# A change to a kernel

A Trainium2 kernel in raw Bass. Each change is traced through the code before it is run; then its result is given, and at the end why.

## The inputs

From the reference program:

~~~python
D_MODEL = 1024
BATCH = 1
SEQ = 256
DEPTH = 2
HEAD_DIM = 64
DIL_GROUPS = ((128, 1), (512, 4), (2048, 16))
HEADS_PER_DIL_GROUP = 4
N_HEADS_A = HEADS_PER_DIL_GROUP * len(DIL_GROUPS)
N_HEADS_B = 6
N_HEADS_C = 6
N_HEADS = N_HEADS_A + N_HEADS_B + N_HEADS_C
MIX_WIDTH = N_HEADS * HEAD_DIM
WIDTH_A = HEADS_PER_DIL_GROUP * HEAD_DIM
WIDTH_B = N_HEADS_B * HEAD_DIM
WIDTH_C = N_HEADS_C * HEAD_DIM
ROPE_DIM = HEAD_DIM // 4
ROPE_THETA = 500000.0
MOBA_BLOCK = 256
MOBA_TOPK = 3
MOBA_QCHUNK = 32
SB_QBLOCK = 128
D_FF = 4 * D_MODEL
N_BRANCHES = 3
NORM_EPS = 1e-6
IN_COLS = 3 * MIX_WIDTH + N_BRANCHES * D_MODEL
GRID_W = 64
CTX_LEN = 256
MIX_WIDTH_2 = D_MODEL
GROUP_WIDTH = MIX_WIDTH_2 // 2
N_Q_HEADS = GROUP_WIDTH // HEAD_DIM
N_KV_HEADS = N_Q_HEADS // 4
KV_WIDTH = N_KV_HEADS * HEAD_DIM
HYENA_WIDTH = GROUP_WIDTH
HYENA_ORDER = 2
HYENA_SHORT_CONV = 3
HYENA_EMB = 33
HYENA_HIDDEN = 64
HYENA_DECAY_TARGET = 1e-2
HYENA_SHORT_DECAY_PCT = 0.3
Q_BLOCK = 128
def setup_inputs(seed=0):
    out = dict(first_inputs(seed))
    for name, value in second_inputs(seed + 1).items():
        if name != "x":
            out[name + "_2"] = value
    return out
def setup_inputs(seed=0):
    import zlib
    import numpy as np
    out = dict(_drawn_inputs(seed))
    spreads = {}
    factors = {'glob_q_norm_2': 8.0,
     'glob_k_norm_2': 8.0,
     'hy_conv_b_2': 2.932,
     'win_q_norm_2': 8.0,
     'win_k_norm_2': 8.0,
     'win_sink_2': 8.0,
     'nat_q_norm_2': 8.0,
     'nat_k_norm_2': 8.0,
     'nat_rpb_2': 36.111}
    for name, (base, spread) in spreads.items():
        noise = np.random.default_rng([zlib.crc32(name.encode()), seed]).standard_normal(out[name].shape)
        drawn = base * np.exp(spread * noise) if base else spread * noise
        out[name] = jnp.asarray(drawn.astype(out[name].dtype))
    for name, factor in factors.items():
        out[name] = (out[name] * factor).astype(out[name].dtype)
    return out
~~~

## The kernel

This version passes the check below. Parts that the changes do not touch are left out, as marked.

~~~python
import math
from contextlib import ExitStack
import numpy as np
import concourse.bass as bass
from concourse import mybir
F32 = mybir.dt.float32
F32R = mybir.dt.float32r
ACT = mybir.ActivationFunctionType
ALU = mybir.AluOpType
AX_X = mybir.AxisListType.X
P = 128
SEQ = 256
D = 1024
KD = D // P
TILES = SEQ // P
DH = 64
# ... lines 17 to 29 left out
T4 = (SEQ + CTX) // P
N4 = T4 * P
QH = 8
KVH = 2
GW = QH * DH
# ... lines 35 to 38 left out
NA_ROWS, NA_COLS, GRID_W = 8, 16, 64
ROWS = SEQ // GRID_W
# ... lines 41 to 49 left out
BANKS = 8
ANY_BANK = tuple(range(BANKS))
ATTENTION_BANKS = (0, 1, 2, 3, 4)
GATE_BANKS = (5, 6, 7)
# ... lines 54 to 135 left out
class Signal:
# ... lines 137 to 142 left out
    def by(self, *key):
        self.count += 1
        assert self.value[key] == self.count, (self.sem, key)
# ... lines 146 to 149 left out
    def __call__(self, instruction, signal=None):
# ... lines 151 to 157 left out
def two_blocks(nc, A, C, out):
    ctx = ExitStack()
    with ctx:
# ... lines 161 to 192 left out
        arena = sb("arena", [P, arena_cols])
# ... lines 194 to 198 left out
        rel_rows = nc.dram_tensor("rel_rows", (GRID_W, QH * REL_R, GRID_W), F32, kind="Internal").ap()
# ... lines 200 to 212 left out
        S = carve(at, 2, 768)
# ... lines 214 to 249 left out
        q2 = carve(at, T4, GW)
        kv2 = carve(at, T4, 2 * KVH * DH)
        k2d = carve([at[0]], T4, KVH, 2 * DH)
        qT2 = carve(at, 2, QH // 2, N4, of=hidden_r, start=qkv_at)
# ... lines 254 to 259 left out
        kT2 = carve([at[0]], 2, KVH, N4, of=keys_r, start=at[0])
# ... lines 261 to 303 left out
        nq = carve(at, TILES, GW)
        kv3 = carve(at, T4, 2 * KVH * DH)
        k3d = carve(at, T4, KVH, 2 * DH)
        nk_at = at[0]
        nk = carve(at, T4, GW)
# ... lines 309 to 311 left out
        assert at[0] == 19 * D and nk_at == 15 * D
        wqT = in_hidden(19 * D, QH // 2, SEQ), in_hidden(14 * D, QH // 2, SEQ)
        wkT = in_acts(base + 6144, KVH, N4), in_acts(base + 7168, KVH, N4)
        nkT = in_acts(base + 4096, QH // 2, N4), in_hidden(20 * D, QH // 2, N4)
        nqT = in_hidden(22 * D, QH // 2, SEQ), in_hidden(23 * D, QH // 2, SEQ)
# ... lines 317 to 321 left out
        rel_bias = carve(at, TILES, QH, SEQ)
# ... lines 323 to 325 left out
        o3T = carve([wq_at], QH // 2, SEQ)
        y3T = carve([nk_at], QH // 2, SEQ)
# ... lines 328 to 341 left out
        high_taken = sem("high_taken")
# ... lines 343 to 414 left out
        gate_exponent = Signal(sem("gate_exponent"), gates_of)
        up_ready = Signal(sem("up_ready"), [(l, m) for l in range(LAYERS) for m in range(16)])
        low_ready = Signal(sem("low_ready"), [("o2",), ("y",), ("y3",)])
# ... lines 418 to 424 stand in the diff
        uses = [0] * BANKS
        opened = [-1] * BANKS
        HALVES = half_list()
        half_at = {k: n for n, k in enumerate(HALVES)}
        loads_of = [2 if k[0] == "out" or by_features(k) else 1 for k in HALVES]
        quarters = [k + (q,) for k in HALVES if k[0] != "ada" for q in range(2)]
        quarter_at = {k: n for n, k in enumerate(quarters)}
        last_use = {}
        half_used = {}
        ended_in = {}
        logged_by = {}
        high_done = {}
        position = {}
        def bank(*key):
            return banks[number[key][0]]
        def filled(*key):
            b, n = number[key]
            return bank_filled[b], n + 1
        def emptied(*key):
            b, n = number[key]
            return bank_emptied[b], n + 1
# ... lines 446 to 475 left out
        def _(pe):
            mm, tr = nc.tensor.matmul, nc.tensor.transpose
            counts = {"used": 0, "order": 0}
            def open_bank(*key, among=ANY_BANK):
                b = min(among, key=lambda x: opened[x])
                number[key] = (b, uses[b])
                if uses[b]:
                    pe.wait_ge(bank_emptied[b], uses[b])
                uses[b] += 1
                opened[b] = max(opened) + 1
                return banks[b]
# ... lines 487 to 494 left out
            def end_quarter(key, ins, *group):
                n = quarter_at[key]
                if group:
                    last_use[n] = filled(*group)
# ... lines 499 to 511 left out
            def norm_transposes(n, scales, x0, tiles, per_bank):
                pe.wait_ge(*scales_ready.at(n))
                for b in range(KD // per_bank):
                    o = open_bank("hT", n, b)
                    for kk in range(per_bank):
                        k = b * per_bank + kk
                        for t in range(tiles):
                            c = (kk * tiles + t) * P
                            ins = mm(o[:, c:c + P], X[:, x0 + t, k * P:(k + 1) * P], scales[:, t, 0:P], start=True, stop=True)
                    close_bank(ins, "hT", n, b)
            def x_transposes(n, banks_of, *added):
                for group in added:
                    pe.wait_ge(*emptied(*group))
                for b in banks_of:
                    o = open_bank("hT", n, b)
# ... lines 527 to 532 left out
            def tokens_by_features(slab, name, acts, tiles, width=512, among=ANY_BANK, ready=None, during=None):
                group = (name,) + slab[1:]
                o = {}
                for k in range(KD):
# ... lines 537 to 543 left out
                    for t in tiles:
                        if k == 0:
                            o[t] = open_bank(*group, t, among=among)
                        ins = product(o[t][:, 0:width], acts(k, t), (wh[:, k % 2, :], wl[:, k % 2, :]), k == 0, k == KD - 1)
                        if k == KD - 1:
                            close_bank(ins, *group, t)
# ... lines 550 to 554 left out
            def run(steps):
                for _ in steps:
                    pass
# ... lines 558 to 599 left out
            for l in range(LAYERS):
# ... lines 601 to 716 left out
                for u in range(len(U) + 2):
# ... lines 718 to 725 left out
                    ended_in[(l, u)] = ended_in[(l, "at")]
                for u in range(len(U)):
                    pe.wait_ge(*emptied("o", l, u))
                for b in range(4):
                    o = open_bank("oT", l, b)
# ... lines 731 to 736 left out
                def turn_merged(c):
                    pe.wait_ge(*merged_ready.at(l, c))
                    for b in range(2 * c, 2 * c + 2):
                        o = open_bank("mT", l, b)
# ... lines 741 to 750 left out
                for c in range(2):
                    for k in range(KD):
# ... lines 753 to 755 left out
                        elif k == 5:
# ... lines 757 to 760 left out
                        for t in range(TILES):
                            group = ("y", l, c, t, br)
                            first, end = k == kinds_k[br][0], k == kinds_k[br][-1]
                            if first:
                                open_bank(*group)
                            ins = product(bank(*group)[:, :], tiles_of(oT)(k, t), (wh[:, k % 2, :], wl[:, k % 2, :]), first, end)
                            if end:
                                close_bank(ins, *group)
                        if k % 2:
                            end_quarter(key, ins, *(group if end else ()))
# ... lines 771 to 779 left out
                for m in range(16):
# ... lines 781 to 784 left out
                    o = open_bank("up", l, m)
# ... lines 786 to 796 left out
                for c in range(2):
                    for t in range(TILES):
                        open_bank("down", l, t, c)
                    for k in range(FF // P):
# ... lines 801 to 811 left out
                        for t in range(TILES):
                            group = ("down", l, t, c)
                            ins = product(bank(*group)[:, :], tiles_of(uT)(k, t), (wh[:, k % 2, :], wl[:, k % 2, :]), k == 0, k == FF // P - 1)
                            if k == FF // P - 1:
                                close_bank(ins, *group)
                        if k % 2:
                            end_quarter(key, ins, *(group if k == FF // P - 1 else ()))
            def gate_rows(l, sequences):
                pe.wait_ge(*ada_ready.at(l))
                for s in range(sequences):
                    for c in range(2):
                        o = open_bank("gateB", l, s, c)
# ... lines 824 to 831 left out
            def project2(l, j, tiles):
                run(tokens_by_features(("in2", l, j), "in2", layer_rows(l), tiles, width=IN2[j][1] - IN2[j][0]))
            def feature_groups(l, j, n):
                for c in range(4):
                    group, key = ("in2f", l, 4 * (j - 2) + c), ("in2", l, j, c // 2, c % 2)
                    o = open_bank(*group, among=GATE_BANKS[:2] if l else GATE_BANKS)
                    wh, wl = (w.rearrange("p (k n) -> p k n", k=KD) for w in split(*key))
                    rows = hT3x if l else hT2
                    for k in range(KD):
                        ins = product(o[:, 0:n], (wh[:, k, :], wl[:, k, :]), (rows[:, 0, k, 0:n], rows[:, 1, k, 0:n]),
                                      k == 0, k == KD - 1)
                        if k == KD - 1:
                            close_bank(ins, *group)
# ... lines 845 to 863 stand in the diff
                    u = 2 * i
                    kind, h, t = U[u]
                    first = SEQ if kind == "G" and t >= TILES else 0
                    if kind == "G":
                        if t == 0:
                            pe.wait_ge(*emptied("heads", 0, 1, h // 4))
                            pe.wait_ge(*emptied("heads", 0, 0, h // 2))
                    elif u == 0 or U[u - 1][0] != kind:
                        for j, n in {"W": ((0, 2), (1, 2)), "N": ((2, 2), (3, 4))}[kind]:
                            for b in range(n):
                                pe.wait_ge(*emptied("heads", 1, j, b))
                    o = [open_bank("s", 2 + l, u + side, among=ATTENTION_BANKS) for side in range(2)]
                    for n, (qp, kp) in enumerate(((0, 0), (1, 0), (0, 1))):
                        for side in range(2):
                            rows = slice(DH * side, DH * (side + 1))
                            if kind == "G":
                                q, k = qT2[:, qp], kT2[:, kp, h // 4]
                            elif kind == "W":
# ... lines 882 to 891 left out
                def second(u):
                    pe.wait_ge(*probs_at(2 + l, u))
                    o = open_bank("p", 2 + l, u, 0, among=ATTENTION_BANKS)
                    for n, _ in enumerate(blocks_of(u)):
                        ins = tr(o[:, n * P:(n + 1) * P], S4[:, u % 4, n * P:(n + 1) * P], ident[:, :])
                    close_bank(ins, "p", 2 + l, u, 0)
                def values(i):
# ... lines 899 to 906 left out
                    o = open_bank("o", 2 + l, i, among=ATTENTION_BANKS)
                    blocks = blocks_of(u)
                    for n, b in enumerate(blocks):
                        for side in range(2):
                            h = U[u + side][1]
                            if kind == "G":
                                v = kv2[:, b, (KVH + h // 4) * DH:(KVH + h // 4 + 1) * DH]
                            elif kind == "W":
                                v = kv3[:, b, (KVH + h // 4) * DH:(KVH + h // 4 + 1) * DH]
# ... lines 916 to 922 left out
                for i in range(PAIRS + 1):
                    ended_in[(2 + l, "at")] = []
                    if i < PAIRS:
                        scores(i)
# ... lines 927 to 935 stand in the diff
                    ended_in[(2 + l, i)] = ended_in[(2 + l, "at")]
            def out2(l, tiles, first, second, ready=None):
                acts = lambda k, t: tiles_of(first)(k, t) if k < 4 else tiles_of(second)(k - 4, t)
                for c in range(2):
                    run(tokens_by_features(("out2", l, c), "out2", acts, tiles, ready=None if c else ready))
            def part_of_tiles(slab, name, acts, tiles, ready=None, during=None):
                for k in range(KD):
# ... lines 943 to 949 left out
                    for t in tiles:
                        group = (name,) + slab[1:] + (t,)
                        if k == 0:
                            open_bank(*group)
                        ins = product(bank(*group)[:, :], acts(k, t), (wh[:, k % 2, :], wl[:, k % 2, :]), k == 0, k == KD - 1)
                        if k == KD - 1:
                            close_bank(ins, *group)
                    if k % 2 and tiles[0] == 0:
                        end_quarter(key, ins, *(group if k == KD - 1 else ()))
            def project_first(tiles, during=None):
                n = 7 if tiles[0] else 5
                part_of_tiles(("in2", 0, 0), "in2", layer_rows(0), tiles, ready=lambda k: emptied("hT", n, k // 2), during=during)
# ... lines 962 to 970 left out
            assert ada_turned[0] == ADA_GROUPS
            project2(0, 1, range(T4))
            def fill0():
                for j in range(2, 7):
                    yield from feature_groups(0, j, N4)
            filler = fill0()
# ... lines 977 to 984 stand in the diff
                    for t in range(TILES):
                        o = open_bank("tap", od, d, t)
                        ins = mm(o[:, :], hidden[1][:, t * P:(t + 1) * P], w3[2 * od + d], start=True, stop=True)
                        close_bank(ins, "tap", od, d, t)
            def energy_product(od):
                pe.wait_ge(*taps_squared.at(od))
                o = open_bank("energy", od)
# ... lines 992 to 994 left out
            def filter_spectra(od):
                pe.wait_ge(*taps_mixed.at(od))
                sums_of = (taps_sums[od], all_taps[od][:, 1])
                for m in range(2):
                    for which in range(2):
                        o = open_bank("spec", od, m, which)
# ... lines 1001 to 1003 left out
                o = open_bank("nyq", od)
# ... lines 1005 to 1007 left out
            def turn_hyena(chunks):
                for c in chunks:
                    o = open_bank("zg", c)
# ... lines 1011 to 1029 left out
            for od in range(2):
                for s in range(2):
# ... lines 1032 to 1034 left out
                    for m in range(2):
                        for which in range(2):
                            o = open_bank("zf", od, s, m, which)
# ... lines 1038 to 1044 left out
                    for ss in inverse_now:
                        pe.wait_ge(*spectrum_ready.at(od, ss))
                        if od == 0:
                            for t in range(TILES):
                                o = open_bank("z1", ss, t)
# ... lines 1050 to 1053 left out
                        else:
                            for c2 in range(2):
                                o = open_bank("y2", ss, c2)
# ... lines 1057 to 1081 left out
            turn_heads(1, 1, lambda c, t: k3d[:, t, c, :], KVH, T4, 1)
            def turn_window_queries(k):
                if k == 4:
                    turn_heads(1, 0, lambda c, t: wq[:, t, c * P:(c + 1) * P], 4, TILES, 2)
# ... lines 1086 to 1092 left out
        def _(act):
# ... lines 1094 to 1098 left out
            def norm_guess(n, tiles, xn, added=None, x0=0):
                for t in range(tiles):
# ... lines 1101 to 1105 left out
                rsqrt_from_sums(n, tiles, x0)
            def rsqrt_from_sums(n, tiles, x0):
                cols = slice(x0, x0 + tiles)
# ... lines 1109 to 1123 left out
            def round_weights(n):
                src, high, _ = raw_quarter(n)
# ... lines 1126 to 1138 left out
            def take_high(ins, *key):
                taken[0] += 1
                run(ins, (high_taken, taken[0]))
                high_done[key] = (high_taken, taken[0])
# ... lines 1143 to 1161 left out
            for l in range(LAYERS):
# ... lines 1163 to 1199 left out
                def take_values(u):
# ... lines 1201 to 1206 left out
                    else:
                        act.wait_ge(*sum_inverted.at(l, u))
                        run(A_(o_tok[:, t, first:first + DH], bank("o", l, u)[:, 0:DH], ACT.Copy, scale=stat[:, u % 4, 2, 1:2]),
                            emptied("o", l, u))
                copied, logs, done, ready = [], [], [], 0
                def copy_gate(key):
# ... lines 1213 to 1217 left out
                    run(A_(copied[-1], bank(*key)[:, :], ACT.Copy, scale=nstat[:, 2, t:t + 1]))
# ... lines 1219 to 1235 left out
                for u in range(len(U) + 2):
# ... lines 1237 to 1259 left out
                    for key in ended_in[(l, u)]:
# ... lines 1261 to 1265 left out
                for b in range(4):
                    splits.due("oT", l, b)
                    act.wait_ge(*filled("oT", l, b))
                    take_high(A_(oT[:, 0, 2 * b:2 * b + 2, :], bank("oT", l, b)[:, :].rearrange("p (a n) -> p a n", a=2), ACT.Copy),
                              "oT", l, b)
                for b in range(4):
                    splits.due("mT", l, b)
                    act.wait_ge(*filled("mT", l, b))
                    take_high(A_(hT[:, 0, 2 * b:2 * b + 2, :], bank("mT", l, b)[:, :].rearrange("p (a n) -> p a n", a=2), ACT.Copy),
# ... lines 1275 to 1281 left out
                for m in range(16):
# ... lines 1283 to 1288 left out
                    take_high(A_(uT[:, 0, 2 * m:2 * m + 2, :], up_tmp[:, m % 2, 0, :].rearrange("p (a n) -> p a n", a=2), ACT.Square),
# ... lines 1290 to 1311 left out
            def copy_and_square(dst, l, j, t, n):
# ... lines 1313 to 1315 left out
                run(A_(dst, bank(*key)[:, 0:n], ACT.Copy))
                w = n if j in (0, 3) else KVH * DH
# ... lines 1318 to 1324 left out
            def take_features(l, key):
                c = key[2]
                splits.due(*key)
                if l == 0 and c < HY_CH:
                    act.wait_ge(*filled(*key))
                    run(A_(uc[:, c, :], bank(*key)[:, :], ACT.Identity, scale=conv_w[:, 1, c:c + 1], bias=conv_w[:, 3, c:c + 1]),
                        conv_begun.by(c))
                else:
                    n, dst = (N4, (ag, hg)) if l == 0 else (SEQ, (wgT, ngT))
# ... lines 1334 to 1344 stand in the diff
                else:
                    take_high(A_(x[:, 2 * b:2 * b + 2, :], bank(*key)[:, :].rearrange("p (a n) -> p a n", a=2), ACT.Copy), *key)
            def attention2(l):
                U = units_of_block2(l)
                def spread_sums(i):
# ... lines 1350 to 1352 left out
                    run(A_(spread[:, :], bank("o", 2 + l, i)[:, P:2 * P], ACT.Copy), sum_spread.by(2 + l, i))
                for i in range(PAIRS + 1):
                    if i >= 2:
                        spread_sums(i - 2)
                    for u in (2 * i - 2, 2 * i - 1) if i else ():
                        n = (2 if U[u][0] == "G" and U[u][2] >= TILES else 4) * P
                        act.wait_ge(*filled("p", 2 + l, u, 0))
                        run(A_(PT2[:, u % 2, 0:n], bank("p", 2 + l, u, 0)[:, 0:n], ACT.Copy), emptied("p", 2 + l, u, 0))
                    for u in (2 * i, 2 * i + 1) if i < PAIRS else ():
# ... lines 1362 to 1368 left out
                            run(A_(st[:, 2, 1:2], sink[:, h:h + 1], ACT.Exp, bias=st[:, 1, 0:1]))
                        src = bank("s", 2, u)[:, 0:n] if kind == "G" else S4[:, u % 4, 0:n]
                        run(A_(S4[:, u % 4, 0:n], src, ACT.Exp, bias=st[:, 1, 0:1], scale=SCALE, accum_out=st[:, 2, 0:1]),
# ... lines 1372 to 1380 stand in the diff
                        act.wait_ge(window_gated, 1)
                        take_high(A_(oT3r[:, 0], o3T, ACT.Copy), "o3")
                spread_sums(PAIRS - 1)
# ... lines 1384 to 1386 left out
            for t in (2, 3, 0, 1):
                copy_and_square(q2[:, t, :], 0, 0, t, GW)
            splits.due("in2", 0, 0, 1, ahead=1)
            heads_rsqrt(0, 0, T4 * QH)
            for t in range(T4):
                copy_and_square(kv2[:, t, :], 0, 1, t, 2 * KVH * DH)
            splits.due("in2", 0, 1, T4 - 1, ahead=1)
# ... lines 1394 to 1403 stand in the diff
                    act.wait_ge(*filled("energy", 0))
                for d in range(2):
                    for t in range(TILES):
# ... lines 1407 to 1416 left out
            def take_hyena(chunks):
                for c in chunks:
# ... lines 1419 to 1428 left out
            take_high(A_(oT2r[:, 0], oT2, ACT.Copy), "o2")
            for s in range(2):
                for c2 in range(2):
                    cols = slice(s * SEQ, (s + 1) * SEQ)
                    act.wait_ge(*out_gated.at("y", s, c2))
                    take_high(A_(yThr[:, 0, 2 * c2:2 * c2 + 2, cols], y_tmp[:, c2, :].rearrange("p (a n) -> p a n", a=2), ACT.Copy), "y", s, c2)
# ... lines 1435 to 1445 left out
            for t in (2, 3, 0, 1):
                copy_and_square(nk[:, t, :], 1, 3, t, GW)
            splits.due("in2", 1, 3, 1, ahead=1)
            heads_rsqrt(1, 3, T4 * QH)
            for t in range(T4):
                copy_and_square(kv3[:, t, :], 1, 1, t, 2 * KVH * DH)
            splits.due("in2", 1, 1, T4 - 1, ahead=1)
            heads_rsqrt(1, 1, T4 * KVH)
            for t in range(TILES):
                copy_out(wq[:, t, :], bank("in2", 1, 0, t)[:, :], "in2", 1, 0, t)
            splits.due("in2", 1, 0, TILES - 1, ahead=1)
            heads_rsqrt(1, 0, TILES * QH)
            for t in range(TILES):
# ... lines 1459 to 1468 stand in the diff
            act.wait_ge(*out_gated.at("y3"))
            take_high(A_(yT3r[:, 0], y3T, ACT.Copy), "y3")
            splits.due("out2", 1, 1, 1)
        @block.vector
        def _(dve):
# ... lines 1474 to 1482 left out
            def norm_finish(n, tiles, xn, x0=0, also=None):
                dve.wait_ge(*rsqrt_guess.at(n))
                v, y, t = nstat[:, 0, x0:x0 + tiles], nstat[:, 2, x0:x0 + tiles], nstat[:, 3, x0:x0 + tiles]
# ... lines 1486 to 1490 left out
                if also is not None:
                    run(V.tensor_tensor(y, y, also, ALU.mult))
                    run.settle()
                if xn is None:
                    return
                for tt in range(tiles):
                    run(V.tensor_scalar(xn[:, tt, 0:P], ident[:, :], nstat[:, 2, x0 + tt:x0 + tt + 1], None, ALU.mult),
                        scales_ready.by(n) if tt == tiles - 1 else None)
            def subtract_high(n):
                if of_last_gates(n):
                    return
                src, high, low = raw_quarter(n)
                dve.wait_ge(high_ready, n + 1)
                run(V.tensor_tensor(low, src, high.bitcast(F32), ALU.subtract), split_done(n))
            splits = Splits(subtract_high)
            def take_low(x, k, value, signal, *key):
                dve.wait_ge(*high_done[key])
                run(V.tensor_tensor(x[:, 1][k], value, x[:, 0][k].bitcast(F32), ALU.subtract), signal)
            def norm_evacuate(n, which, l, banks_of, due=True):
                for b in banks_of:
                    if due:
                        splits.due("hT", n, b)
                    dve.wait_ge(*high_done["hT", n, b])
                    for kk in range(2):
                        k = 2 * b + kk
                        run(V.scalar_tensor_tensor(out=hT[:, 1, k, :], in0=bank("hT", n, b)[:, kk * SEQ:(kk + 1) * SEQ],
                                                   scalar=g_cols[:, which, l, k:k + 1], in1=hT[:, 0, k, :].bitcast(F32),
                                                   op0=ALU.mult, op1=ALU.subtract), emptied("hT", n, b) if kk else None)
# ... lines 1519 to 1542 left out
            def sequence_evacuate(n, l, s, dst, tmp, banks_of=range(4)):
                run.settle()
                for b in banks_of:
                    splits.due("hT", n, b)
                    dve.wait_ge(*high_done["hT", n, b])
# ... lines 1548 to 1552 left out
                    run(V.tensor_tensor(dst[:, 1, 2 * b:2 * b + 2, :], tmp[:, :, 0:SEQ], dst[:, 0, 2 * b:2 * b + 2, :].bitcast(F32),
                                        ALU.subtract), emptied("hT", n, b))
                    run.settle()
            def hidden_layer(n):
# ... lines 1557 to 1562 left out
                run(V.tensor_scalar(k, k, ROUND, None, ALU.subtract))
# ... lines 1564 to 1574 left out
            for l in range(LAYERS):
# ... lines 1576 to 1695 left out
                for b in range(4):
                    splits.due("oT", l, b)
                    dve.wait_ge(*filled("oT", l, 3))
                    dve.wait_ge(*high_done["oT", l, b])
# ... lines 1700 to 1703 left out
                def take_merged(c):
                    for b in range(2 * c, 2 * c + 2):
                        splits.due("mT", l, b)
                        dve.wait_ge(*high_done["mT", l, b])
# ... lines 1708 to 1754 left out
                for m in range(16):
# ... lines 1756 to 1761 left out
                    dve.wait_ge(*high_done["up", l, m])
# ... lines 1763 to 1765 left out
                    run(V.tensor_tensor(uT[:, 1, k, :], v.rearrange("p (a n) -> p a n", a=2), uT[:, 0, k, :].bitcast(F32),
                                        ALU.subtract), up_ready.by(l, m))
# ... lines 1768 to 1793 left out
            def heads_norm(l, j, x, tiles, heads, g, rope, dup, ready, dues=()):
                def rounded(point):
                    if point < len(dues) and dues[point] is not None:
                        splits.due(dues[point])
                n = tiles * heads
# ... lines 1799 to 1802 left out
                x3 = x.rearrange("p t (h d) -> p t h d", h=heads)
                at = squares_at.get((l, j), 0)
                sq = arena[:, at:at + n * DH]
                if (l, j) not in squares_at:
                    for t in range(tiles):
                        run(V.tensor_tensor(sq.rearrange("p (t h d) -> p t h d", t=tiles, h=heads)[:, t], x3[:, t], x3[:, t], ALU.mult))
# ... lines 1809 to 1818 left out
                for t in range(tiles):
                    r = y[:, t * heads:(t + 1) * heads].unsqueeze(2).to_broadcast([P, heads, DH])
# ... lines 1821 to 1823 left out
                if g is not None:
                    gb = head_gain[:, g, :].unsqueeze(1).to_broadcast([P, heads, DH])
                    for t in range(tiles):
# ... lines 1827 to 1829 left out
                if rope:
                    hd = DH // 2
                    for t in range(TILES):
                        x0, x1 = x3[:, t, :, 0:DH:2], x3[:, t, :, 1:DH:2]
                        cos = rope_b[:, t, 0:hd].unsqueeze(1).to_broadcast([P, heads, hd])
                        sin = rope_b[:, t, hd:DH].unsqueeze(1).to_broadcast([P, heads, hd])
                        r = [work[:, (4 * t + m) * 256:(4 * t + m) * 256 + heads * hd].rearrange("p (h d) -> p h d", h=heads)
# ... lines 1837 to 1842 left out
                        run(V.tensor_tensor(x0, r[0], r[1], ALU.subtract))
# ... lines 1844 to 1847 left out
                if dup is not None:
# ... lines 1849 to 1854 left out
            def silu_finish(l, key, first=0, end=None):
                c = key[2] - HY_CH
                n, dst = (N4, (ag, hg)) if l == 0 else (SEQ, (wgT, ngT))
                end = n if end is None else end
# ... lines 1859 to 1865 left out
            def take_features(l, key):
                splits.due(*key)
                c = key[2]
                if l or c >= HY_CH:
                    return silu_finish(l, key)
                dve.wait_ge(*conv_begun.at(c))
                b = bank(*key)[:, :].rearrange("p (s n) -> p s n", s=2)
                u = uc[:, c, :].rearrange("p (s n) -> p s n", s=2)
                for s in range(2):
                    run(V.scalar_tensor_tensor(out=u[:, s, 1:SEQ], in0=b[:, s, 0:SEQ - 1], scalar=conv_w[:, 0, c:c + 1],
                                               in1=u[:, s, 1:SEQ], op0=ALU.mult, op1=ALU.add))
                run.settle()
# ... lines 1878 to 1886 stand in the diff
                else:
                    k = slice(2 * b, 2 * b + 2)
                    run(V.tensor_tensor(low[:, k, :], bank(*key)[:, :].rearrange("p (a n) -> p a n", a=2), high[:, k, :].bitcast(F32),
                                        ALU.subtract), emptied(*key))
            def attention2(l):
# ... lines 1892 to 1928 left out
                def take_values(i):
                    kind, h, t = U[2 * i]
                    o = bank("o", 2 + l, i)
                    dst = {"G": o2T, "W": o3T, "N": y3T}[kind][:, h // 2, t * P:(t + 1) * P]
                    dve.wait_ge(*sum_spread.at(2 + l, i))
# ... lines 1934 to 1940 stand in the diff
                        for key in ended_in.get((3, i - back), ()):
                            silu_finish(1, key, first, first + P)
# ... lines 1943 to 1951 stand in the diff
                    else:
                        finish_gates(i)
                    if i >= 2:
# ... lines 1955 to 1958 left out
            def add_gated(l, n, columns, tiles, gate_b):
                for c in columns:
                    for t in tiles:
# ... lines 1962 to 1968 left out
                        run(V.tensor_tensor(X[:, t, cols], X[:, t, cols], w, ALU.add),
                            x_added.by(n) if c and t == tiles[-1] else None)
# ... lines 1971 to 1984 left out
                dve.wait_ge(*emptied("in2", 0, 0, t))
            turn_ada()
            modulation(1)
# ... lines 1988 to 2008 stand in the diff
                for d in range(2):
                    for t in range(TILES):
# ... lines 2011 to 2016 left out
            def mix_taps(od):
# ... lines 2018 to 2021 left out
                run(V.tensor_tensor(taps[:, 1], taps[:, 0], taps[:, 1], ALU.subtract), taps_mixed.by(od))
# ... lines 2023 to 2057 left out
            for od in range(2):
                for s in range(2):
# ... lines 2060 to 2063 left out
                    for m in range(2):
# ... lines 2065 to 2075 left out
                        run(V.tensor_tensor(re, re, t0, ALU.subtract))
# ... lines 2077 to 2085 left out
                for s in range(2):
# ... lines 2087 to 2090 left out
                    else:
# ... lines 2092 to 2099 left out
                        for c2 in range(2):
                            y3 = y_tmp[:, c2, :].rearrange("p (a n) -> p a n", a=2)
                            k = slice(2 * c2, 2 * c2 + 2)
                            dve.wait_ge(*high_done["y", s, c2])
                            run(V.tensor_tensor(yThr[:, 1, k, cols], y3, yThr[:, 0, k, cols].bitcast(F32), ALU.subtract),
# ... lines 2105 to 2119 left out
            after_nk, after_wk, after_wq, after_nq = (next_slab(c) for c in (1, 0, 2, 4))
            heads_norm(1, 3, nk, T4, QH, None, False, None, [("in2", 1, 3, t) for t in (2, 3, 0, 1)], after_nk[0:2])
            heads_norm(1, 1, kv3[:, :, 0:KVH * DH], T4, KVH, 3, True, k3d, [("in2", 1, 1, t) for t in range(T4)],
# ... lines 2123 to 2132 stand in the diff
            run.settle()
            attention2(1)
            run.settle()
# ... lines 2136 to 2139 left out
        def _(pool):
            run = Steps(pool, pool_step)
            G = nc.gpsimd
            G.memset(cond[:, :, :], 0.0).then_inc(cond_zeroed, 1)
            n = QH * REL_R
# ... lines 2145 to 2158 left out
            for n, name in enumerate(("norm_mix", "norm_mlp", "norm_g_2")):
# ... lines 2160 to 2165 left out
            for n, name in enumerate(("glob_q", "glob_k", "win_q", "win_k", "nat_q", "nat_k")):
# ... lines 2167 to 2170 left out
            for n, name in enumerate(("hy_b1_2", "hy_b2_2", "hy_freq_2")):
                loads.append((hid[:, n:n + 1], A[name].rearrange("a n -> n a")))
            assert len(loads) == LATE, len(loads)
            pool.wait_ge(*qk_roped.at(0, 1))
            with nc.allow_non_contiguous_dma("small vectors, once"):
# ... lines 2176 to 2178 left out
                for dst, src in loads:
                    pool.dma_start(dst, src).then_inc(late_loaded, 16)
            pool.wait_ge(*merged_ready.at(1, 1))
            pool.dma_start(final_g, A["norm_final"].partition_broadcast(P)).then_inc(final_g_loaded, 16)
            for dst, src in ((positions, C["positions"]), (hyena_w1, A["hy_w1_2"][0]), (hyena_w2, A["hy_w2_2"][0])):
                pool.dma_start(dst, src).then_inc(hidden_loaded, 16)
# ... lines 2185 to 2198 left out
            for r in range(ROWS):
                part = slice(r % 2 * GRID_W, (r % 2 + 1) * GRID_W)
                src = rel_rows.rearrange("c (h r) k -> c h r k", h=QH)[:, :, NA_ROWS - 1 - r:NA_ROWS - 1 - r + ROWS, :]
                pool.dma_start(rel_bias[part, r // 2, :, :], src.rearrange("c h r k -> c h (r k)")).then_inc(bias_loaded, 16)
# ... lines 2203 to 2205 left out
            for t in range(TILES):
                for h in range(QH):
# ... lines 2208 to 2210 left out
            for q, n in enumerate(filter(of_last_gates, range(len(quarters)))):
# ... lines 2212 to 2217 left out
                src, high, low = raw_quarter(n)
                pool.wait_ge(high_ready, n + 1)
                G.tensor_tensor(low, src, high.bitcast(F32), ALU.subtract).then_inc(gates_split, 1)
            pool.wait_ge(*high_done["o3",])
            G.tensor_tensor(oT3r[:, 1], o3T, oT3r[:, 0].bitcast(F32), ALU.subtract).then_inc(window_split, 1)
        @block.sync
        def _(sp):
# ... lines 2225 to 2229 left out
            assert len(masks) == MASKS, len(masks)
            rows = lambda w: w.rearrange("(k p) n -> p k n", p=P)
            for n, key in enumerate(HALVES):
# ... lines 2233 to 2236 left out
                if key == ("in", 0, 5, 0):
                    for dst, src in masks:
                        sp.dma_start(dst, src).then_inc(masks_loaded, 16)
# ... lines 2240 to 2296 left out
~~~

## The check

Each version is built for the chip and then run in the instruction-level simulator with its race detector on. The run must end, and the outputs must be finite and agree with the reference within bounds. A version can fail by a data race, a semaphore race, a deadlock, NaN or inf, wrong values, a read of memory that it has not written, or a refusal by the build. The simulator fills memory that was never written with NaN and refuses most reads of bytes that still belong to an earlier tile. The race detector takes semaphore waits and drains, with what follows from them, as order. Queue order serves between TensorE's matmuls and transposes, except in the row-tile case below; on another engine it does not order a compute instruction's write after an earlier compute instruction's read, whatever the distance. It also counts as data races, when nothing orders them, two engines on one PSUM bank and 32-partition quadrant, reads included; two matmuls from different row tiles of one tiling mode into one bank and quadrant; and two Pool instructions in which different Q7 cores both read or both write the same 16 partitions, the cores being counted from each operand's start partition. A wait on an engine's compute instruction covers its earlier compute instructions. Most reads of SBUF or PSUM bytes last written under another tensor's name are refused, padding included.

## Change 1, to the kernel above

~~~diff
--- before.py
+++ after.py
@@ -418,7 +418,8 @@
         out_gated = Signal(sem("out_gated"), [("o2",), ("y", 0, 0), ("y", 0, 1), ("y", 1, 0), ("y", 1, 1), ("y3",)])
         window_gated = sem("window_gated")
         window_split = sem("window_split")
-        late_heads = {i: (group,) for i, group in enumerate(((2, 0), (2, 1), (3, 0), (3, 1), (3, 2), (3, 3)))}
+        late_heads = ({1: (0, 1), 2: (1, 1), 3: (0, 2), 5: (0, 3)},
+                      dict(enumerate(((2, 0), (2, 1), (3, 0), (3, 1), (3, 2), (3, 3)))))
         PAIRS = len(units_of_block2(0)) // 2
         assert PAIRS == len(units_of_block2(1)) // 2
         number = {}
@@ -845,19 +846,26 @@
                             end_quarter(key, ins, *group)
                             ended_in.setdefault((2 + l, "at"), []).append(group)
                         yield
-            def turn_heads(l, j, src, chunks, tiles, per_bank, only=None):
+            def turn_heads(l, j, src, chunks, tiles, per_bank, only=None, among=ANY_BANK):
                 pe.wait_ge(*heads_ready.at(l, j))
                 for b in range(chunks // per_bank) if only is None else (only,):
-                    o = open_bank("heads", l, j, b, among=ANY_BANK if only is None else GATE_BANKS[2:])
+                    o = open_bank("heads", l, j, b, among=among)
                     for m in range(per_bank):
                         for t in range(tiles):
                             ins = tr(o[:, (m * tiles + t) * P:(m * tiles + t + 1) * P], src(b * per_bank + m, t), ident[:, :])
                     close_bank(ins, "heads", l, j, b)
-            def turn_late_heads(j, b):
-                if j == 2:
-                    turn_heads(1, 2, lambda c, t: nq[:, t, c * P:(c + 1) * P], 4, TILES, 2, b)
+            def turn_joint_heads(j, b, among):
+                if j == 0:
+                    turn_heads(0, 0, lambda c, t: q2[:, t, c * P:(c + 1) * P], 4, T4, 1, b, among)
                 else:
-                    turn_heads(1, 3, lambda c, t: nk[:, t, c * P:(c + 1) * P], 4, T4, 1, b)
+                    turn_heads(0, 1, lambda c, t: k2d[:, t, c, :], KVH, T4, 1, b, among)
+            def turn_late_heads(l, j, b):
+                if l == 0:
+                    turn_joint_heads(j, b, GATE_BANKS)
+                elif j == 2:
+                    turn_heads(1, 2, lambda c, t: nq[:, t, c * P:(c + 1) * P], 4, TILES, 2, b, GATE_BANKS[2:])
+                else:
+                    turn_heads(1, 3, lambda c, t: nk[:, t, c * P:(c + 1) * P], 4, T4, 1, b, GATE_BANKS[2:])
             def attention2(l, filler, per_pair):
                 U = units_of_block2(l)
                 def scores(i):
@@ -927,9 +935,8 @@
                     if i:
                         second(2 * i - 2)
                         second(2 * i - 1)
-                    if l == 1 and i in late_heads:
-                        for group in late_heads[i]:
-                            turn_late_heads(*group)
+                    if i in late_heads[l]:
+                        turn_late_heads(l, *late_heads[l][i])
                     advance(filler, per_pair if i < PAIRS else 1000)
                     if i:
                         values(i - 1)
@@ -977,8 +984,8 @@
             ended_in[(2, "at")] = []
             advance(filler, 24)
             ended_in[(2, "before")] = ended_in[(2, "at")]
-            turn_heads(0, 1, lambda c, t: k2d[:, t, c, :], KVH, T4, 1)
-            turn_heads(0, 0, lambda c, t: q2[:, t, c * P:(c + 1) * P], 4, T4, 1)
+            turn_joint_heads(1, 0, ANY_BANK)
+            turn_joint_heads(0, 0, ANY_BANK)
             attention2(0, filler, 8)
             def taps_products(od):
                 for d in range(2):
@@ -1334,11 +1341,14 @@
                     c -= HY_CH
                     act.wait_ge(*filled(*key))
                     run(A_(dst[c // 4][:, c % 4, :], bank(*key)[:, 0:n], ACT.Exp, scale=-1.0), silu_exp.by(l, c))
-            def take_head_high(j, b, due=True):
-                key = ("heads", 1, j, b)
+            def take_head_high(l, j, b, due=True):
+                key = ("heads", l, j, b)
                 if due:
                     splits.due(*key)
                 act.wait_ge(*filled(*key))
+                if l == 0:
+                    take_high(A_((qT2, kT2)[j][:, 0, b, :], bank(*key)[:, :], ACT.Copy), *key)
+                    return
                 x = (wqT, wkT, nqT, nkT)[j][0]
                 if j % 2:
                     take_high(A_(x[:, b, :], bank(*key)[:, :], ACT.Copy), *key)
@@ -1372,9 +1382,8 @@
                             emptied("s", 2, u) if kind == "G" else probs_ready.by(2 + l, u))
                     if i < PAIRS:
                         splits.due("s", 2 + l, 2 * i + 1)
-                    if l == 1 and i in late_heads:
-                        for group in late_heads[i]:
-                            take_head_high(*group, due=False)
+                    if i in late_heads[l]:
+                        take_head_high(l, *late_heads[l][i], due=False)
                     for key in ended_in[(2 + l, i)]:
                         take_features(l, key)
                     if l == 1 and i == 12:
@@ -1394,10 +1403,8 @@
             heads_rsqrt(0, 1, T4 * KVH)
             for key in ended_in[(2, "before")]:
                 take_features(0, key)
-            for j, n in ((1, KVH), (0, QH // 2)):
-                for b in range(n):
-                    act.wait_ge(*filled("heads", 0, j, b))
-                    take_high(A_((qT2, kT2)[j][:, 0, b, :], bank("heads", 0, j, b)[:, :], ACT.Copy), "heads", 0, j, b)
+            for j in (1, 0):
+                take_head_high(0, j, 0, due=False)
             attention2(0)
             def square_taps(od):
                 if od:
@@ -1459,10 +1466,10 @@
                 copy_out(nq[:, t, :], bank("in2", 1, 2, t)[:, :], "in2", 1, 2, t)
             splits.due("in2", 1, 2, TILES - 1, ahead=1)
             for b in range(KVH):
-                take_head_high(1, b)
+                take_head_high(1, 1, b)
             heads_rsqrt(1, 2, TILES * QH)
             for b in range(2):
-                take_head_high(0, b)
+                take_head_high(1, 0, b)
             for t in range(T4):
                 copy_out(nv[:, t, :], bank("in2", 1, 4, t)[:, :], "in2", 1, 4, t)
             attention2(1)
@@ -1878,9 +1885,13 @@
                 for s in range(2):
                     run(V.scalar_tensor_tensor(out=u[:, s, 0:SEQ - 1], in0=b[:, s, 1:SEQ], scalar=conv_w[:, 2, c:c + 1],
                                                in1=u[:, s, 0:SEQ - 1], op0=ALU.mult, op1=ALU.add), emptied(*key) if s else None)
-            def take_head_low(j, b):
-                key = ("heads", 1, j, b)
+            def take_head_low(l, j, b):
+                key = ("heads", l, j, b)
                 dve.wait_ge(*high_done[key])
+                if l == 0:
+                    x = (qT2, kT2)[j]
+                    run(V.tensor_tensor(x[:, 1, b, :], bank(*key)[:, :], x[:, 0, b, :].bitcast(F32), ALU.subtract), emptied(*key))
+                    return
                 high, low = (wqT, wkT, nqT, nkT)[j]
                 if j % 2:
                     run(V.tensor_tensor(low[:, b, :], bank(*key)[:, :], high[:, b, :].bitcast(F32), ALU.subtract), emptied(*key))
@@ -1934,7 +1945,7 @@
                     run(V.tensor_tensor(dst, o[:, 0:P], spread[:, :], ALU.mult), emptied("o", 2 + l, i))
                 def finish_gates(i):
                     if l == 0:
-                        for key in ended_in[(2, i - 1)] if i else ():
+                        for key in ended_in[(2, i - 1)] if i else ended_in[(2, "before")][1:]:
                             take_features(0, key)
                         return
                     for back, first in ((1, 0), (2, P)):
@@ -1943,9 +1954,8 @@
                 for i in range(PAIRS + 2):
                     if 1 <= i <= PAIRS:
                         invert_sums(i - 1)
-                    if l == 1 and i - 1 in late_heads:
-                        for group in late_heads[i - 1]:
-                            take_head_low(*group)
+                    if i - 1 in late_heads[l]:
+                        take_head_low(l, *late_heads[l][i - 1])
                     if i < PAIRS:
                         maximum(2 * i)
                         maximum(2 * i + 1)
@@ -1988,21 +1998,9 @@
             heads_norm(0, 0, q2, T4, QH, 0, True, None, [("in2", 0, 0, t) for t in (2, 3, 0, 1)],
                        [None, quarter_at["in2", 0, 1, 1, 0]])
             heads_norm(0, 1, kv2[:, :, 0:KVH * DH], T4, KVH, 1, True, k2d, [("in2", 0, 1, t) for t in range(T4)])
-            def take_heads_low(*groups):
-                for j, b in groups:
-                    dve.wait_ge(*high_done["heads", 0, j, b])
-                    x = (qT2, kT2)[j]
-                    run(V.tensor_tensor(x[:, 1, b, :], bank("heads", 0, j, b)[:, :], x[:, 0, b, :].bitcast(F32), ALU.subtract),
-                        emptied("heads", 0, j, b))
-            before = ended_in[(2, "before")]
-            assert len(before) == 3
-            take_heads_low((1, 0), (0, 0))
-            take_features(0, before[0])
-            take_heads_low((1, 1), (0, 1))
-            take_features(0, before[1])
-            take_heads_low((0, 2))
-            take_features(0, before[2])
-            take_heads_low((0, 3))
+            take_head_low(0, 1, 0)
+            take_head_low(0, 0, 0)
+            take_features(0, ended_in[(2, "before")][0])
             attention2(0)
             def scale_taps(od):
                 taps = all_taps[od]
@@ -2123,10 +2121,10 @@
                        [None] + after_wk[0:3])
             heads_norm(1, 0, wq, TILES, QH, 2, True, None, [("in2", 1, 0, t) for t in range(TILES)], after_wq)
             for b in range(KVH):
-                take_head_low(1, b)
+                take_head_low(1, 1, b)
             heads_norm(1, 2, nq, TILES, QH, 4, False, None, [("in2", 1, 2, t) for t in range(TILES)], after_nq[0:2])
             for b in range(2):
-                take_head_low(0, b)
+                take_head_low(1, 0, b)
             dve.wait_ge(bias_loaded, BIASES * 16)
             dve.wait_ge(bias_masked, 1)
             run(V.memset(no_mask, 0.0))
~~~

### Trace

1. The hunks in diff order:
- `late_heads` becomes a pair of dicts; block 0 gets `{1: (0, 1), 2: (1, 1), 3: (0, 2), 5: (0, 3)}`.
- `turn_heads` takes `among`. `turn_joint_heads` reads `q2` or `k2d`. `turn_late_heads` takes `l` and uses GATE_BANKS 5, 6, 7 for block 0.
- PE `attention2` turns late heads for both blocks.
- Before `attention2(0)`, PE now turns only heads (1,0) and (0,0) instead of all six.
- Act `take_head_high` gains a block 0 branch writing `(qT2, kT2)[j][:, 0, b, :]`. Its loop and the code before attention follow suit.
- DVE `take_head_low` gains the matching branch, and `finish_gates(0)` takes `ended_in[(2, "before")][1:]`. The explicit interleave of lows and features is removed.
- Block 1 call sites gain a leading `1`.

2. Are the late heads in time for their scores? PE waits `emptied("heads", 0, 1, h // 4)` and `emptied("heads", 0, 0, h // 2)` when t == 0. The order of `units_of_block2` is not printed. With heads outside and four tiles inside, 32 units make 16 pairs, and head pairs start at i = 0, 4, 8, 12. Key (0,1) is opened at i = 1 for use at 4. Keys (1,1) and (0,2) are opened at 2 and 3 for use at 8, and (0,3) at 5 for use at 12. Each `number[key]` then exists before its wait.

3. Can the gate banks deadlock? `advance(filler, 24)` opens three feature groups of eight steps each, in banks 5, 6, 7. At i = 0 the filler opens c = 3 in the bank of `before[0]`, taken by DVE ahead of `attention2(0)`.
   At i = 1 head (0,1) takes the bank of `before[1]`, and c = 4 that of `before[2]`. Both are released by `finish_gates(0)`, whose call for i < PAIRS stands in left-out lines. At i = 2 head (1,1) takes the bank of c = 3, released by `finish_gates(1)`, and the filler takes the bank of head (0,1), released by DVE at its i = 2.
   That DVE step waits for Act's i = 1 work, which needs PE work already issued and DVE's own earlier maxima of i = 1. On the printed lines no cycle forms. A later trip, i = 3, has the same shape with head (0,2).

4. Are Act and DVE in matching order? Act takes all three "before" features, then heads (1,0) and (0,0). DVE takes the same two lows, `before[0]`, and then the other two features. `take_head_low` waits `high_done[key]`, set by `take_high` for the same key. The signals `emptied(*key)` are one per opened bank. The operands are the old ones: ScalarE and VectorE reading PSUM and writing SBUF, with one PSUM input per VectorE instruction. These are legal.

5. What happens to the sources that are now read later? Old PE order was all of `k2d`, then all of `q2`, and Act began no `qT2` write before `filled("heads", 0, 0, 0)`, which followed every read of `k2d`. That protection matters if the places overlap. The carving lines are:
   `k2d = carve([at[0]], T4, KVH, 2 * DH)`
   `qT2 = carve(at, 2, QH // 2, N4, of=hidden_r, start=qkv_at)`
   The first passes a fresh list, so `at[0]` is not advanced. The second therefore starts at the same column, expressed in `hidden_r`, whose column zero is `qkv_at`. `k3d`, by contrast, is carved with `at` itself and keeps its own place. The body of `carve` is left out. The copied cursor, and the old order of k before q, both read as a deliberate overlay.

6. Sizes: `k2d` holds 4 × 2 × 128 = 1024 columns per partition, ordered t, c, d. `qT2` high for b = 0 is columns 0..511 of the overlay and for b = 1 columns 512..1023. So `qT2[:, 0, 0, :]` covers `k2d` tiles t = 0 and 1 for both c, and `qT2[:, 0, 1, :]` covers t = 2 and 3.

7. Run of the new order. PE transposes `k2d[:, t, 0, :]`, then `q2` chunk 0, and closes bank (0,0). Act waits for that and writes `qT2[:, 0, 0, :]`, destroying `k2d[:, 0:2, 1, :]`, which has not been turned yet. At i = 2 PE runs `turn_joint_heads(1, 1, GATE_BANKS)` and reads `k2d[:, 0, 1, :]`, columns 128..255. Those bytes now hold rounded queries written through `hidden_r`.

8. Is that first read a race? Act's write of (0,0) reaches DVE through `high_done`, and DVE's `emptied` reaches PE in `scores(0)` before i = 2. The overwrite at t = 0 is therefore ordered and certain, so no race is needed for the fault. The read takes bytes last written under the other tensor's name, which the check refuses.

9. For t = 2 and 3 Act writes `qT2[:, 0, 1, :]` at its i = 1, after the Exp that `second(2)` and `second(3)` need. PE's turn at i = 2 waits on `heads_ready`, which is old, and on a bank released by a feature. No printed line orders Act's head write against this PE read, so a data race stands there as well. It comes after t = 0 in the same group of transposes. The reads of `q2` at later i do not share this overlay on the printed lines.

10. Weighing: the banks and waits close, but the late turn of key head 1 reads `k2d` after `qT2` has taken its place. First met, on every schedule, is the t = 0 read of bytes that belong to `hidden_r`. The race at t = 2 follows. If `hidden_r` were only a view of one named tensor, the fault would appear as that race or as wrong keys for heads 4 to 7. The forecast is a refused read of stale bytes.

Verdict before the run: it reads memory that it has not written, or goes out of bounds (chance of passing: 7 in 100).

### Result

The version failed with a data race.

~~~text
RaceCondition: Single-core race (core 0)
READ(arena) without proper synchronization with prior op WRITE(hidden_r_50) which is Activation instruction #843, but this READ is only synchronized with Activation instructions through #842.
Prior Instruction I-11281 : ACT Activation wait:S[bank_filled6]>=36 out=[dt.float32r@hidden_r_50_set+3584:[[16384, 128], [1, 512]]] in=[dt.float32@bank6_set:[[512, 128], [1, 512]], 0, 1, 0] func=ActivationFunctionType.Copy  update:S[high_taken]++1
Current Instruction I-6465 :  PE Matmult out=[dt.float32@bank5_set+256:[[512, 128], [1, 128]]] in=[dt.float32@ident_set:[[128, 128], [1, 128]], dt.float32@arena_set+14976:[[30720, 128], [1, 128]]] start_tensor_calc=True stop_tensor_calc=True is_transpose=True tile_size=(128, 128) tile_position=(0, 0) 
~~~

## Trying a fix

Step 9 found it: Activation #843 writes `qT2[:, 0, 1, :]` at `hidden_r_50+3584`; the PE read at `arena+14976` is `k2d[:, 2, 1, :]`. Both key heads must be turned before query head 0. A likely `o2T` overlay on `q2` puts head (0,3) at risk too.

~~~diff
--- before.py
+++ after.py
@@ -419,5 +419,5 @@
         window_gated = sem("window_gated")
         window_split = sem("window_split")
-        late_heads = ({1: (0, 1), 2: (1, 1), 3: (0, 2), 5: (0, 3)},
+        late_heads = ({1: (0, 1), 2: (0, 2), 3: (0, 3)},
                       dict(enumerate(((2, 0), (2, 1), (3, 0), (3, 1), (3, 2), (3, 3)))))
         PAIRS = len(units_of_block2(0)) // 2
@@ -986,4 +986,5 @@
             ended_in[(2, "before")] = ended_in[(2, "at")]
             turn_joint_heads(1, 0, ANY_BANK)
+            turn_joint_heads(1, 1, ANY_BANK)
             turn_joint_heads(0, 0, ANY_BANK)
             attention2(0, filler, 8)
@@ -1404,6 +1405,6 @@
             for key in ended_in[(2, "before")]:
                 take_features(0, key)
-            for j in (1, 0):
-                take_head_high(0, j, 0, due=False)
+            for j, b in ((1, 0), (1, 1), (0, 0)):
+                take_head_high(0, j, b, due=False)
             attention2(0)
             def square_taps(od):
@@ -2000,4 +2001,5 @@
             heads_norm(0, 1, kv2[:, :, 0:KVH * DH], T4, KVH, 1, True, k2d, [("in2", 0, 1, t) for t in range(T4)])
             take_head_low(0, 1, 0)
+            take_head_low(0, 1, 1)
             take_head_low(0, 0, 0)
             take_features(0, ended_in[(2, "before")][0])
~~~

`filled("heads", 0, 0, 0)` now follows every `k2d` read, so no `qT2` write can precede one. Three early heads leave two attention banks for `scores(0)`. The gate banks rotate as before through i = 3. Turning (0,3) there puts it ahead of `values(3)`, which covers `o2T` if it lies on `q2`, as `o3T` does on `wq`. A buffer in left-out lines that reuses `q2` even earlier is the remaining risk. Chance of passing: 80 in 100.

The patched version passed the check.

The patched version passed the simulator's check, and was not run on a chip. The patch cures the fault: key head (1,1) is turned before any `qT2` write. It gives up the late turn of (1,1). Moving (0,2) to i = 2 and (0,3) to i = 3 also shortens their delay. The reason given, an `o2T` overlay on `q2`, guesses at left-out lines, and no run tested that hunk alone, so the need for it is unproven.

## Why change 1 failed

The deciding rule comes from the check and the message: semaphore waits and drains, with what follows from them, order Act's write against PE's read. A wait that covers Act's earlier instructions does not cover a later head write.

The first kernel turned both `k2d` heads before any of `q2`, and Act waited on `filled("heads", 0, j, b)` before each copy. The wait for (0,0) thus covered every `k2d` read.

A chip would be harmed: head (0,0) already overwrote `k2d[:, 0:2, 1, :]`, in order, so key head 1 is wrong on any schedule (not run).

The trace in hindsight. Steps 5 to 7 found the cause, and step 9 named the reported pair. Steps 8 and 10 went wrong in the ranking. Step 10's "First met, on every schedule, is the t = 0 read" rested on step 8's claim that this read would be refused. The message reports t = 2, and no refusal of the t = 0 read was printed. Why the name rule of the check did not fire there, the message does not say.

Step 10 placed the race second and allowed it as the first report only if `hidden_r` were a view of one named tensor. The message gives the write and the read two names, `hidden_r_50` and `arena`, with rows of 16384 and 30720 elements, so it does not show that condition to hold, and the race was reported all the same. The race lacked a wait whatever the schedule, so it was a firm forecast unless the stale read ahead of it was refused.

Step 3's banks agree with the message. The patched version has neither fault.

To carry over. When a read is moved later, check whether its source shares columns with a buffer that the earlier order let another engine fill only afterwards. Where one overlaid read is ordered but stale and another has no wait at all, count the unordered one as certain when forecasting the first report, unless the stale one is met first and refused; the check refuses most such reads, not all.
